# A change to a kernel

A Trainium2 kernel in raw Bass. Each change is traced through the code before it is run; then its result is given, and at the end why.

## The inputs

From the reference program:

~~~python
D_MODEL = 1024
BATCH = 1
SEQ = 2048
DEPTH = 1
HEAD_DIM = 64
ATTN_GROUPS = ((128, 1), (512, 4), (2048, 16))
N_ATTN_GROUPS = len(ATTN_GROUPS)
HEADS_PER_GROUP = 8
N_ATTN_HEADS = N_ATTN_GROUPS * HEADS_PER_GROUP
ATTN_OUT_WIDTH = HEADS_PER_GROUP * HEAD_DIM
QKV_WIDTH = 3 * N_ATTN_HEADS * HEAD_DIM
BLOCK = 128
REL_BUCKETS = 32
REL_MAX_DIST = 2048
SSM_WIDTH = D_MODEL // 2
SSM_GROUP = 16
SSM_GROUPS = SSM_WIDTH // SSM_GROUP
SSM_STATE = 64
IN_WIDTH = QKV_WIDTH + SSM_WIDTH + 2 * D_MODEL
N_EXPERTS = 32
TOP_K = 4
D_FF = D_MODEL
SWIGLU_LIMIT = 7.0
SWIGLU_ALPHA = 1.702
EPS = 1e-6
kernel_name = "hybrid_dilated_attn_s5_moe_block"
~~~

The reference program's inputs, by name, type and shape:

~~~text
x: float32 [1, 2048, 1024]
g_mix: float32 [1, 1024]
w_in: float32 [1, 1024, 7168]
q_gain: float32 [1, 3, 64]
k_gain: float32 [1, 3, 64]
rel_bias: float32 [32, 24]
ssm_a_re: float32 [1, 32, 64]
ssm_a_im: float32 [1, 32, 64]
ssm_log_dt: float32 [1, 32]
ssm_b_re: float32 [1, 32, 64, 16]
ssm_b_im: float32 [1, 32, 64, 16]
ssm_c_re: float32 [1, 32, 16, 64]
ssm_c_im: float32 [1, 32, 16, 64]
ssm_d: float32 [1, 512]
w_glu: float32 [1, 512, 512]
b_glu: float32 [1, 512]
w_attn_proj: float32 [1, 512, 1024]
w_ssm_proj: float32 [1, 512, 1024]
w_out: float32 [1, 1024, 1024]
g_ffn: float32 [1, 1024]
w_router: float32 [1, 1024, 32]
b_router: float32 [1, 32]
w_gate_up: float32 [1, 32, 1024, 2048]
b_gate_up: float32 [1, 32, 2048]
w_down: float32 [1, 32, 1024, 1024]
b_down: float32 [1, 32, 1024]
~~~

## The kernel

This version passes the check below. Parts that the changes do not touch are left out, as marked.

~~~python
import math
from contextlib import ExitStack
import numpy as np
import concourse.bass as bass
from concourse import mybir
ALU = mybir.AluOpType
ACT = mybir.ActivationFunctionType
AX = mybir.AxisListType
F32 = mybir.dt.float32
F32R = mybir.dt.float32r
I32 = mybir.dt.int32
U32 = mybir.dt.uint32
ds = bass.ds
P = 128
D = 1024
KD = D // P
S = 2048
NT = S // P
DH = 64
GROUPS = ((128, 1), (512, 4), (2048, 16))
HG = 8
AW = HG * DH
NFT = AW // P
QKV = 3 * len(GROUPS) * AW
EPS = 1e-6
CH = 512
# ... lines 27 to 33 left out
SG, SC, SN = 32, 16, 64
# ... lines 35 to 52 left out
class Tools:
# ... lines 54 to 61 left out
    def sem(self, name):
        self.taken.append(self.nc.alloc_semaphore(f"{self.tag}_{name}"))
        return self.taken[-1]
    def give_back(self):
        for sem in self.cleared:
            self.nc.release_semaphore(sem)
        Tools.used = Tools.used + self.taken
    def clear_used(self, pool):
        for sem in Tools.used:
            pool.sem_clear(sem)
        self.cleared, Tools.used = Tools.used, []
    def sems(self, names):
        return [self.sem(n) for n in names.split()]
class Steps:
    def __init__(self, eng, sem, base=0):
        self.eng, self.sem, self.base, self.n = eng, sem, base, 0
    def __call__(self, ins):
        self.n += 1
        ins.then_inc(self.sem, 1)
        self.eng.wait_ge(self.sem, self.base + self.n)
def stop_until(eng, sem, value, tick):
    eng.wait_ge(sem, value)
# ... lines 84 to 86 left out
def make_constants(nc, ident, upper, ones):
    with ExitStack() as ctx:
        t_ = Tools(nc, ctx, "cst")
        filled, made = t_.sems("filled made")
# ... lines 91 to 102 left out
def project(nc, x, g_row, w_in, ident, ssm, rel_bias, onehot, prm, rho, s5_d, rows_d, rep_d, u_d, qkv_d, gate_d,
            pads, fills, sums_d, comb_d, early, rows0):
    XR, RAW, RING, OR, KH = 3, 5, 6, 4, KD // 2
    NJ, NQ = CH // P, 7
# ... lines 107 to 119 left out
    COPY, Q, GATE = "copy", "q", "gate"
    qkv = lambda g, i: ((i * NG + g) * AW, (g, i))
    gate = lambda n: (QKV + SW + n * AW, n)
    mats = [(COPY, (QKV, None), qkv(0, 2)), (COPY, qkv(1, 2), qkv(2, 2)), (GATE, gate(0), gate(1)), (GATE, gate(2), gate(3))]
    mats += [(Q, qkv(g, 0), qkv(g, 1)) for g in range(NG)]
    A11, A12, S2, S3, A22, S1, S4 = range(7)
    A21 = S4
    T1, T3, T4, T2 = range(4)
    plain = [(A11, ("w", 0, 0), True, None), (A12, ("w", 1, 0), False, "all"),
             (A11, ("w", 0, 1), True, None), (A12, ("w", 1, 1), False, "all"),
             (A21, ("w", 0, 0), True, None), (A22, ("w", 1, 0), False, "all"),
             (A21, ("w", 0, 1), True, None), (A22, ("w", 1, 1), False, "all")]
    plain_to = (None, (0, 0), None, (1, 0), None, (0, 1), None, (1, 1))
    seven = [(A11, ("w", 0, 0), True, "c1"), (A12, ("w", 1, 0), True, "c11"), (S2, ("t", T2), False, "u2"),
             (S3, ("t", T3), False, "u3"), (A22, ("t", T4), False, "all"), (S1, ("t", T1), True, "c22"),
             (S4, ("w", 1, 1), False, "c12")]
    seven_to = (None, (0, 0), None, None, (0, 1), (1, 1), (1, 0))
    prods = []
    for half, order in ((0, (0, 1, 2, 3, 4, 5, 6)), (1, (1, 4, 5, 0, 6, 2, 3))):
        for q in order:
            direct = (half, q) == (0, 0)
            for (o, b, start, post), to in zip(plain if direct else seven, plain_to if direct else seven_to):
                prods.append((half, q, o, b, start, post, to))
    NX = len(prods)
    NSTEP = NX * NJ
    NS = NX * KH
    act_post, dve_post, bank_free, outs, out_of, readers, last_use = {}, {}, {}, [], {}, {}, {}
    seen, before_u, u_read = {}, {}, {}
    for g in range(NSTEP):
        (half, q, o, b, start, post, to), j = prods[g // NJ], g % NJ
        bank = 4 + j % 2 if post == "c11" else j
        bank_free[g] = seen.get(bank)
        if post in ("c1", "u2", "u3", "all"):
            act_post[g] = len(act_post) + 1
            seen[bank] = ("act", act_post[g])
            if post != "all":
                before_u[g] = u_read.get(("b" if post == "u2" else "a", j))
        elif post:
            dve_post[g] = len(dve_post) + 1
            seen[bank] = ("dve", dve_post[g])
            u_read["b" if post == "c12" else "a", j] = dve_post[g]
        if to is not None:
            out_of[g] = len(outs)
            outs.append((g, mats[q][0], mats[q][1 + to[0]], half, to[1], j))
        last_use[half, o, j] = g
    u_ready = {g: act_post[g - NJ * {"c11": 1, "c22": 2, "c12": 4}[prods[g // NJ][5]]] for g in dve_post}
    q_no = {e: n for n, e in enumerate(e for e, v in enumerate(outs) if v[1] == Q)}
    g_no = {e: n for n, e in enumerate(e for e, v in enumerate(outs) if v[1] == GATE and v[0] in dve_post)}
    FIRST = NJ * len(plain)
    BASE = FIRST + 5 * NJ * len(seven)
    SECOND = BASE + NJ * len(seven)
    blocks_, block_at = [], {}
    for b in range(2 * NJ):
        blocks_ += [(0, A11 if b < NJ else A21, b % NJ), (0, A12 if b < NJ else A22, b % NJ)]
    NB0 = len(blocks_)
    for o in range(7):
        for j in range(NJ):
            block_at[BASE + NJ * o + NJ + 1 + j] = len(blocks_)
            blocks_.append((1, o, j))
    NB1 = len(blocks_)
    needs = {}
    for i, (half, o, j) in enumerate(blocks_):
        uses = [g for g in range(NSTEP) if g % NJ == j and prods[g // NJ][0] == half and prods[g // NJ][2] == o
]
        needs[uses[0]] = i + 1
    SUMMED = ((S1, A21, A22, ALU.add), (S2, S1, A11, ALU.subtract), (S3, A11, A21, ALU.subtract), (S4, A12, S2, ALU.subtract))
    sum_needs = {FIRST + NJ * o: 2 * n + 2 for n, (o, _, _, _) in enumerate(SUMMED)}
    sum_ops_at = {}
    for n in range(8 * len(SUMMED)):
        sum_ops_at.setdefault(17 + n * 2 // 3, []).append(n)
    sum_high_at = {18 + n * 2 // 3: 2 * (n // 8) + n % 8 // 3 for n in range(8 * len(SUMMED)) if n % 8 in (2, 5)}
    buffer_free = [None] * NB0
    for half, o, j in blocks_[NB0:]:
        buffer_free.append(max(g for g in range(NSTEP) if g % NJ == j and prods[g // NJ][0] == 0 and prods[g // NJ][2] == o) + 1)
    LOAD_AT = {1: 3, 2: 4, 3: 5, 5: 6, 10: 7}
# ... lines 195 to 202 stand in the diff
    PADS_AT = range(ZERO + 6, TABLES, 7)
    def at(m, t):
        return round((m * NT + t) * NSTEP / (14 * NT))
    REP_AT = [at(BIAS + 1, 4) + 5 * n for n in range(16)]
    last_u = max(e for e, v in enumerate(outs) if v[1] == COPY and v[2][1] is None)
    U_AT = outs[last_u][0] + 12
    with ExitStack() as ctx:
        t_ = Tools(nc, ctx, "prj")
        ah, al = ([t_.sb(f"{n}{o}", [P, KH, CH], F32R) for o in range(7)] for n in ("ah", "al"))
        raw = [rows0[:, r * AW:(r + 1) * AW] for r in range(3)] + [t_.sb(f"raw{r}", [P, AW])[:, :] for r in range(3, RAW)]
        wh, wl = (t_.sb(n, [P, RING, AW], F32R) for n in ("wh", "wl"))
        ua, ub = ([t_.sb(f"{n}{j}", [P, AW]) for j in range(NJ)] for n in ("ua", "ub"))
        wt = early[:, :].rearrange("p (n w) -> p n w", n=4)
        xt = [t_.sb(f"x{r}", [P, D]) for r in range(XR)]
        gb = t_.sb("gb", [P, D])
        sq = t_.sb("sq", [P, AW])
        ot = [t_.sb(f"o{r}", [P, AW]) for r in range(OR)]
        pr, pi, rr, ri, br, bi, cr, ci = (t_.sb(n, [P, PAIRS, w]) for n, w in prm)
        fst = t_.sb("fst", [2 * SC, W + SC])
        dsk = t_.sb("dsk", [2 * SC, PAIRS])
        ss = t_.sb("ss", [P, 4])
        ms, rms, rstd = (t_.sb(n, [P, 2]) for n in ("ms", "rms", "rstd"))
        hss, hms, hrms, hrstd = (t_.sb(n, [P, 2, HG]) for n in ("hss", "hms", "hrms", "hrstd"))
        pt = [t_.ps(f"t{h}") for h in range(2)]
        po = [t_.ps(f"p{n}") for n in range(6)]
        x_in = [t_.sem(f"x_in{r}") for r in range(XR)]
        raw_in = [t_.sem(f"raw_in{r}") for r in range(RAW)]
        o_out = [t_.sem(f"o_out{r}") for r in range(OR)]
        block_in = [t_.sem(f"block_in{r}") for r in range(4)]
        u_lead, map_lead = t_.sems("u_lead map_lead")
        (g_in, ss_ready, ms_ready, rms_ready, rstd_ready, h_ready, turned, high_ready, low_ready, wh_ready, wl_ready,
         w_free, mm, act_done, dve_done, gated, q_done, summed, sq_ready, hss_ready, hms_ready, hrms_ready,
         hrstd_ready) = t_.sems(
            "g_in ss_ready ms_ready rms_ready rstd_ready h_ready turned high_ready low_ready wh_ready wl_ready "
            "w_free mm act_done dve_done gated q_done summed sq_ready hss_ready hms_ready hrms_ready hrstd_ready")
        (sum_in, sum_step, sum_ready, sum_out, comb_ready, comb_out, a12_out, blk_step, blk_sum, blk_high,
         blk_ready) = t_.sems("sum_in sum_step sum_ready sum_out comb_ready comb_out a12_out blk_step blk_sum blk_high blk_ready")
        tab_out = [t_.sem(f"tab_out{z}") for z in range(2)]
        zeroed, pads_out = t_.sems("zeroed pads_out")
        (prm_in, dt_ready, step, decay_known, rho_ready, tab_ready, hot_in, negated, rows_mm, rows_saved,
         rows_out, rep_out) = t_.sems("prm_in dt_ready step decay_known rho_ready tab_ready hot_in negated rows_mm rows_saved "
                             "rows_out rep_out")
        cpad_out = [t_.sem(f"cpad_out{z}") for z in range(2)]
        (c_in, step_p, blocks_ready, cpad_ready, inm_ready, in_turned, first_mm, inT_saved, first_saved, inT_out,
         first_out, step_f) = t_.sems("c_in step_p blocks_ready cpad_ready inm_ready in_turned first_mm inT_saved first_saved inT_out "
                              "first_out step_f")
        def place(t, at, *shape):
            n = int(np.prod(shape))
            v = t[:, at:at + n]
            return v if len(shape) == 1 else v.rearrange("p (a b) -> p a b", b=shape[1])
        vv = [place(xt[0], 2 * PAIRS * n, 2 * PAIRS) for n in range(16)]
        lr, li, dt, lre = (place(xt[0], 512 + PAIRS * n, PAIRS) for n in range(4))
        turn_r, turn_i = ([place(xt[0], 576 + PAIRS * (2 * l + r), PAIRS) for l in range(7)] for r in range(2))
        pw = [place(xt[1], PAIRS * 8 * n, PAIRS, 8) for n in range(4)]
        t16 = [place(xt[1], 512 + PAIRS * SC * n, PAIRS, SC) for n in range(2)]
        br0, bi0 = (place(gb, PAIRS * SC * n, PAIRS, SC) for n in range(2))
        tabs = [[place(t, BP * NC * r, BP, NC) for r in range(2)] for t in (xt[2], gb)]
        tt4 = [place(xt[1], BP * NC // 2 * n, BP, NC // 2) for n in range(4)]
        rel = xt[0][0:BUCKETS + 1, 0:NG * HG]
        hot = [t[0:BUCKETS + 1, at:at + STEPS_W] for t, at in ((xt[0], 128), (xt[1], 0), (xt[1], 512))]
        rows = [t[0:HG, at:at + STEPS_W] for t, at in ((xt[2], 0), (xt[2], 512), (gb, 0))]
        cpad = [place(xt[z], 0, 2, OM) for z in range(2)]
        ctmp = [place(xt[z], 2 * OM, TS + 1, SC) for z in range(2)]
        bblk = [place(xt[z], 3 * OM, 2, 2 * SC) for z in range(2)]
        inm = [place(xt[2], 2 * W * z, 2, W) for z in range(2)]
        itmp = [place(gb, W * n, TS, SC) for n in range(2)]
        inT = place(gb, 2 * W, 2 * KT, P)
        first_ = fst[:, 0:W]
        skip = fst[:, W:W + SC]
        pair_at = {at(CONST + p // 4, CONST_AT[p % 4]): p for p in range(PAIRS)}
        store_map_at = {at(CONST + p // 4, CONST_AT[p % 4] + 1): p for p in range(PAIRS)}
        store_pair_at = {at(CONST + p // 4, CONST_AT[p % 4] + 2): p for p in range(PAIRS)}
        def xbuf(n):
            return n % XR if n < 2 * NJ else (n - 2 * NJ) % 2
        def x_value(n):
            return 16 * sum(xbuf(i) == xbuf(n) for i in range(n + 1))
        def block_buf(i):
            n = (i - NB0) % 4
            return wt[:, n, :], block_in[n], 16 * ((i - NB0) // 4) + 16
        def splits_at(g):
            x, j = divmod(g, NJ)
            if x + 1 == NX:
                return []
            s = (x + 1) * KH
            return ([], [s], [s + 1], [s + 2, s + 3])[j]
        def u_of(g):
            return (ub if prods[g // NJ][5] in ("u2", "c12") else ua)[g % NJ]
        def bank(g):
            return po[4 + g % NJ % 2 if prods[g // NJ][5] == "c11" else g % NJ]
        with nc.Block() as block:
            @block.gpsimd
            def _(pool):
# ... lines 295 to 301 stand in the diff
                    go_sum(pool.tensor_tensor(b22, b22, b11, ALU.subtract))
                    pool.tensor_tensor(b21, b21, b22, ALU.subtract).then_inc(sum_ready, 1)
                def row_sums(n):
                    xl, xu, z = xt
                    lo, hi = slice(0, AW), slice(AW, D)
                    pool.wait_ge(h_ready, 2 * NJ + 2 * n + 2)
                    pool.tensor_tensor(z[:, lo], xu[:, lo], xu[:, hi], ALU.add).then_inc(comb_ready, 1)
                    pool.tensor_tensor(z[:, hi], xl[:, lo], xu[:, lo], ALU.subtract).then_inc(comb_ready, 1)
                    pool.wait_ge(comb_ready, 4 * n + 2)
                    pool.tensor_tensor(xu[:, lo], z[:, lo], xl[:, lo], ALU.subtract).then_inc(comb_ready, 1)
                    pool.wait_ge(comb_ready, 4 * n + 3)
                    pool.wait_ge(a12_out, 16 * n + 16)
                    pool.tensor_tensor(xl[:, hi], xl[:, hi], xu[:, lo], ALU.subtract).then_inc(comb_ready, 1)
                for g in range(SUM_AT[-1] + 3):
                    if g - 2 in SUM_AT:
                        weight_sums(SUM_AT.index(g - 2))
                    if g - 6 in PAIR_AT:
                        row_sums(PAIR_AT.index(g - 6))
                    if g == ZERO:
                        pool.wait_ge(comb_out, stored[NJ])
                        pool.memset(xt[2][:, :], 0.0).then_inc(zeroed, 1)
                go = Steps(pool, step_p)
                def outer(dst, power, factor, p, n):
                    return pool.tensor_tensor(dst[:, 0:n, :], power[:, p, 0:n].unsqueeze(2).to_broadcast([P, n, SC]),
                                              factor[:, p, :].unsqueeze(1).to_broadcast([P, n, SC]), ALU.mult)
                def output_map(p):
                    z = p % 2
                    if p >= 2:
                        pool.wait_ge(cpad_out[z], 16 * (p // 2))
                        pool.wait_ge(first_mm, p - 1)
                    flat = lambda t: t.rearrange("p j c -> p (j c)")
                    outer(ctmp[0], pr, cr, p, TS + 1)
                    go(outer(ctmp[1], pi, ci, p, TS + 1))
                    go(pool.tensor_tensor(cpad[z][:, 0, :], flat(ctmp[0]), flat(ctmp[1]), ALU.subtract))
                    outer(ctmp[0], pi, cr, p, TS + 1)
                    go(outer(ctmp[1], pr, ci, p, TS + 1))
                    pool.tensor_tensor(cpad[z][:, 1, :], flat(ctmp[0]), flat(ctmp[1]), ALU.add).then_inc(cpad_ready, 1)
                    pool.wait_ge(cpad_ready, p + 1)
                def input_map(p):
                    z = p % 2
                    if p >= 2:
                        pool.wait_ge(in_turned, p - 1)
                    flat = lambda t: t.rearrange("p j c -> p (j c)")
                    outer(itmp[0], rr, br, p, TS)
                    go(outer(itmp[1], ri, bi, p, TS))
                    go(pool.tensor_tensor(inm[z][:, 0, :], flat(itmp[0]), flat(itmp[1]), ALU.subtract))
                    outer(itmp[0], rr, bi, p, TS)
                    go(outer(itmp[1], ri, br, p, TS))
                    pool.tensor_tensor(inm[z][:, 1, :], flat(itmp[0]), flat(itmp[1]), ALU.add).then_inc(inm_ready, 1)
                    pool.wait_ge(inm_ready, p + 1)
                pool.wait_ge(c_in, 48)
                pool.wait_ge(rows_out, 16 * NG)
                for p in range(PAIRS):
                    output_map(p)
                    input_map(p)
            @block.sync
            def _(sp):
                def load_slice(s):
                    x, kk = divmod(s, KH)
                    half, q, o, b, _, _, _ = prods[x]
                    if s >= RAW:
                        sp.wait_ge(wl_ready, s - RAW + 1)
                    if b[0] == "w":
                        k, col = b[1] * KH + kk, mats[q][1 + b[2]][0]
# ... lines 366 to 372 stand in the diff
                    if n < 2 * NJ:
                        b = n
                        if b >= XR:
                            sp.wait_ge(turned, 2 * (b - XR) + 2)
                    else:
                        pair, upper = divmod(n - 2 * NJ, 2)
                        b = 2 * NJ + upper * NJ + pair
                    sp.dma_start(xt[xbuf(n)][:, :], x[b * P:(b + 1) * P, :]).then_inc(x_in[xbuf(n)], 16)
                def load_pair(n):
                    if n == 0:
                        sp.wait_ge(blk_ready, 2 * len(SUMMED))
                    else:
                        sp.wait_ge(comb_out, stored[n])
                    load_x(2 * NJ + 2 * n)
                    load_x(2 * NJ + 2 * n + 1)
                def store_rows_of(n):
                    xl, xu, z = xt
                    lo, hi = slice(0, AW), slice(AW, D)
                    sp.wait_ge(h_ready, 2 * NJ + 2 * n + 2)
                    sp.dma_start(comb_d[n, A12], xl[:, hi]).then_inc(a12_out, 16)
                    sp.dma_start(comb_d[n, A11], xl[:, lo]).then_inc(comb_out, 16)
                    sp.dma_start(comb_d[n, A22], xu[:, hi]).then_inc(comb_out, 16)
                def store_row_sums(n):
                    xl, xu, z = xt
                    lo, hi = slice(0, AW), slice(AW, D)
                    for i, (o, src) in enumerate(((S1, z[:, lo]), (S3, z[:, hi]), (S2, xu[:, lo]), (S4, xl[:, hi]))):
                        sp.wait_ge(comb_ready, 4 * n + i + 1)
                        sp.dma_start(comb_d[n, o], src).then_inc(comb_out, 16)
# ... lines 401 to 425 stand in the diff
                def load_maps():
                    sp.wait_ge(comb_out, stored[NJ])
                    for dst, src in ((lr, a_re), (li, a_im), (br0, b_re), (bi0, b_im)):
                        sp.dma_start(dst, src).then_inc(prm_in, 16)
                    for h in range(2):
                        sp.dma_start(dt[SN * h:SN * (h + 1), :], on_rows(log_dt[h], SN)).then_inc(prm_in, 16)
                def store_table(b):
                    sp.wait_ge(tab_ready, b + 1)
                    for r in range(2):
                        sp.dma_start(tab_d[:, r, b * BP:(b + 1) * BP, :], tabs[b % 2][r]).then_inc(tab_out[b % 2], 16)
                def load_rows():
                    for z in range(2):
                        sp.wait_ge(tab_out[z], 16 * PAIRS // BP)
                    sp.dma_start(rel[0:BUCKETS, :], rel_bias).then_inc(hot_in, 16)
                    for g in range(NG):
                        sp.dma_start(hot[g], onehot[:, g, :]).then_inc(hot_in, 16)
                def store_map(p):
                    sp.wait_ge(cpad_ready, p + 1)
                    sp.dma_start(cpad_d[:, p, :, :], cpad[p % 2]).then_inc(cpad_out[p % 2], 16)
                def store_pair(p):
                    sp.wait_ge(inT_saved, p + 1)
                    sp.dma_start(inT_d[:, p, :, :], inT).then_inc(inT_out, 16)
                    sp.wait_ge(first_saved, p + 1)
                    sp.dma_start(first_d[:, p, :], first_).then_inc(first_out, 16)
                def store_rows():
                    sp.wait_ge(rows_saved, NG)
                    for g in range(NG):
                        sp.dma_start(rows_d[g * HG:(g + 1) * HG, :], rows[g]).then_inc(rows_out, 16)
                load_x(0)
                load_slice(0)
                load_slice(1)
                load_x(1)
                load_slice(2)
                load_slice(3)
                load_x(2)
                load_slice(KH)
                loaded = KH + 1
                for g in range(NSTEP):
                    if g in LOAD_AT:
                        load_x(LOAD_AT[g])
                    ahead = min(NS, (g // NJ + 1) * KH + RAW + (0, 0, 1, 2)[g % NJ])
                    while loaded < ahead:
                        load_slice(loaded)
                        loaded += 1
                    if g - 5 in SUM_AT:
                        store_sums(SUM_AT.index(g - 5))
                    if g - 6 in PAIR_AT:
                        store_rows_of(PAIR_AT.index(g - 6))
                    if g - 9 in PAIR_AT:
                        store_row_sums(PAIR_AT.index(g - 9))
                    if g in PAIR_AT:
                        load_pair(PAIR_AT.index(g))
                    if g in SUM_AT:
                        load_sums(SUM_AT.index(g))
                    if g + 4 in block_at:
                        load_block(block_at[g + 4])
                    if g == LOAD_MAPS:
                        load_maps()
                        for dst, src in ((cr, c_re), (ci, c_im)):
                            sp.dma_start(dst[:, :, :], src).then_inc(c_in, 16)
                        sp.dma_start(dsk[:, :], d_skip).then_inc(c_in, 16)
                    if g in PADS_AT[:len(pads)]:
                        if g == PADS_AT[0]:
                            sp.wait_ge(zeroed, 1)
                        sp.dma_start(pads[PADS_AT.index(g)], xt[2][:, :]).then_inc(pads_out, 16)
                    if g == PADS_AT[len(pads)]:
                        for dst, src in fills:
                            sp.dma_start(dst, src).then_inc(pads_out, 16)
                    if g in store_map_at:
                        store_map(store_map_at[g])
                    if g in store_pair_at:
                        store_pair(store_pair_at[g])
                    if g in (TABLES + 9, TABLES + 16, TABLES + 23, TABLES + 30):
# ... lines 499 to 503 left out
                    if g in REP_AT:
                        n = REP_AT.index(g) * P // len(REP_AT)
# ... lines 506 to 528 left out
            def _(pe):
# ... lines 530 to 538 left out
                def turn_block(i):
                    src, sem, value = block_buf(i)
                    pe.wait_ge(sem, value)
# ... lines 542 to 564 left out
                for g in range(NSTEP):
# ... lines 566 to 573 left out
                    if g in sum_needs:
                        pe.wait_ge(blk_ready, sum_needs[g])
# ... lines 576 to 579 left out
                    for kk in range(KH):
                        s = x * KH + kk
                        if g == 0 and kk == KH // 2:
# ... lines 583 to 586 left out
                        if mats[q][0] == GATE:
                            cols = slice(j * P, (j + 1) * P)
                            pairs = ((w[:, cols], h[:, kk, :]), (w[:, cols], l[:, kk, :]), (wlow[:, cols], h[:, kk, :]))
                        else:
                            toks = slice(j * P, (j + 1) * P)
                            pairs = ((h[:, kk, toks], w), (h[:, kk, toks], wlow), (l[:, kk, toks], w))
                        for n, (lhs, rhs) in enumerate(pairs):
                            last = pe.matmul(bank(g)[:, :], lhs, rhs, start=(start and kk == 0 and n == 0),
                                             stop=(kk == KH - 1 and n == 2), skip_group_check=True)
                        if kk == KH - 1:
                            last.then_inc(mm, 1)
                        elif j == NJ - 1:
# ... lines 599 to 612 left out
            def _(act):
                act.dma_start(gb[:, :], on_rows(g_row, P)).then_inc(g_in, 16)
                def square(n):
# ... lines 616 to 618 left out
                    for h in range(2):
                        if n or h:
                            act.wait_ge(ss_ready, 2 * n + h)
                        act.activation(sq[:, :], xt[xbuf(n)][:, h * AW:(h + 1) * AW], ACT.Square,
# ... lines 623 to 626 left out
                def high(i):
# ... lines 628 to 631 left out
                    act.activation(ah[o][:, :, j * P:(j + 1) * P], pt[i % 2][:, :].rearrange("p (k n) -> p k n", k=KH),
                                   ACT.Copy).then_inc(high_ready, 1)
                def split(s):
                    act.wait_ge(raw_in[s % RAW], 16 * (s // RAW) + 16)
                    if s >= RING:
                        x, kk = divmod(s - RING, KH)
                        if kk == KH - 1:
                            act.wait_ge(mm, x * NJ + NJ)
                        else:
                            act.wait_ge(w_free, x * (KH - 1) + kk + 1)
                    act.activation(wh[:, s % RING, :], raw[s % RAW], ACT.Copy).then_inc(wh_ready, 1)
                def sum_high(n):
                    o, kks = SUMMED[n // 2][0], slice(n % 2 * 2, n % 2 * 2 + 2)
                    act.wait_ge(blk_sum, n + 1)
                    act.activation(ah[o][:, kks, :], place(xt[n % 2], 0, KH // 2, CH), ACT.Copy).then_inc(blk_high, 1)
# ... lines 647 to 676 left out
                def store(e):
# ... lines 678 to 680 left out
                    elif e in g_no:
                        act.wait_ge(gated, g_no[e] + 1)
                    elif g in act_post:
# ... lines 684 to 690 left out
                    elif where is None:
# ... lines 692 to 716 left out
                for g in range(NSTEP + 4):
# ... lines 718 to 738 left out
                    if g - 4 in PAIR_AT:
                        n = 2 * NJ + 2 * PAIR_AT.index(g - 4)
# ... lines 741 to 750 left out
            def _(dve):
                tt, tsc, stt = dve.tensor_tensor, dve.tensor_scalar, dve.scalar_tensor_tensor
                def mean(b):
                    z = slice(b % 2, b % 2 + 1)
# ... lines 755 to 761 left out
                def normalise(b):
                    z = slice(b % 2, b % 2 + 1)
# ... lines 764 to 770 left out
                def low(i):
                    half, o, j = blocks_[i]
                    part = (slice(None), slice(None), slice(j * P, (j + 1) * P))
                    dve.wait_ge(high_ready, i + 1)
                    tt(al[o][part], pt[i % 2][:, :].rearrange("p (k n) -> p k n", k=KH), ah[o][part].bitcast(F32),
# ... lines 776 to 807 left out
                go_blk = Steps(dve, blk_step)
                def sum_op(n):
                    o, x, y, op = SUMMED[n // 8]
                    part, what = ((0, 0), (0, 1), (0, 2), (1, 0), (1, 1), (1, 2), (0, 3), (1, 3))[n % 8]
                    kks = slice(part * 2, part * 2 + 2)
# ... lines 813 to 817 left out
                    whole, top = (place(xt[i], 0, KH // 2, CH) for i in (part, 2))
                    if what == 0:
                        go_blk(tt(whole, lo(x), lo(y), op))
                    elif what == 1:
                        go_blk(tt(top, hi(x), hi(y), op))
                    elif what == 2:
                        tt(whole, whole, top, ALU.add).then_inc(blk_sum, 1)
                        dve.wait_ge(blk_sum, 2 * (n // 8) + part + 1)
                    else:
                        dve.wait_ge(blk_high, 2 * (n // 8) + part + 1)
                        tt(al[o][:, kks, :], whole, hi(o), ALU.subtract).then_inc(blk_ready, 1)
                        dve.wait_ge(blk_ready, 2 * (n // 8) + part + 1)
# ... lines 830 to 847 left out
                def maps():
                    t4 = vv[8:12]
                    one, two = slice(0, PAIRS), slice(PAIRS, 2 * PAIRS)
# ... lines 851 to 939 left out
                def table(b):
                    ct, sn = tabs[b % 2]
                    q = slice(b * BP, (b + 1) * BP)
                    if b >= 2:
                        dve.wait_ge(tab_out[b % 2], 32 * (b // 2))
                    elif b == 0:
# ... lines 946 to 965 left out
                def blocks(p):
                    for h in range(2):
                        rows, cols = slice(SN * h, SN * (h + 1)), slice(SC * h, SC * (h + 1))
                        dve.tensor_copy(bblk[p % 2][rows, 0, cols], br[rows, p, :]).then_inc(blocks_ready, 1)
                        tsc(bblk[p % 2][rows, 1, cols], bi[rows, p, :], -1.0, None, ALU.mult).then_inc(blocks_ready, 1)
# ... lines 971 to 1006 left out
                for g in range(NSTEP + 3):
# ... lines 1008 to 1025 left out
                    if g - 4 in PAIR_AT:
                        n = 2 * NJ + 2 * PAIR_AT.index(g - 4)
# ... lines 1028 to 1044 left out
def s5(nc, u_d, ident, rho, s5_d, y_out, loads, early, rows0):
# ... lines 1046 to 1051 left out
    with ExitStack() as ctx:
        t_ = Tools(nc, ctx, "s5")
# ... lines 1054 to 1060 left out
        inT = [[rows0[:, q * AW:(q + 1) * AW].rearrange("p (k r n) -> p k r n", k=KT, r=2) for q in range(BP - 1)] +
# ... lines 1062 to 1073 left out
        next_in, half_ordered = t_.sems("next_in half_ordered")
        tok_in = [None] + [t_.sem(f"tok_in{f}") for f in range(1, NB)]
        tab_in, map_in, cpad_in, f_in, y_stored = ([t_.sem(f"{n}{z}") for z in range(2)] for n in (
            "tab_in", "map_in", "cpad_in", "f_in", "y_stored"))
        (ordered, zeroed, u_turned, u8_ready, x_mm, x_saved, step_v, rotated, scanned, st_ready, y_mm, y_saved, o_turned,
         o_saved) = t_.sems(
            "ordered zeroed u_turned u8_ready x_mm x_saved step_v rotated scanned st_ready y_mm y_saved o_turned "
            "o_saved")
        with nc.Block() as block:
            @block.sync
            def _(sp):
                tokens = u_d.rearrange("(p j) c -> p j c", j=TS)
                def load_tok(f):
                    cols = slice(f * P, (f + 1) * P)
                    sp.dma_start(tok[:, :, cols], tokens[:, :, cols]).then_inc(tok_in[f], 16)
                def load_maps(b):
                    q = slice(b * BP, (b + 1) * BP)
# ... lines 1091 to 1104 left out
                def load_outputs(b):
                    q = slice(b * BP, (b + 1) * BP)
# ... lines 1107 to 1157 left out
            def _(pe):
                def turn_inputs(p):
# ... lines 1160 to 1162 left out
                    elif p == BP // 2:
# ... lines 1164 to 1171 left out
                def chunk_states(p):
                    b, q = divmod(p, BP)
                    pe.wait_ge(u8_ready, p + 1)
                    if q == 0:
                        if b % 2:
                            pe.wait_ge(map_in[1], 16 * (b // 2) + 16)
                        elif b:
# ... lines 1179 to 1183 left out
                    for r in range(2):
                        for h in range(2):
                            rows = slice(SN * h, SN * (h + 1))
# ... lines 1187 to 1270 left out
            def _(dve):
                tt, stt = dve.tensor_tensor, dve.scalar_tensor_tensor
                go = Steps(dve, step_v)
                def scan(b):
                    z = b % 2
                    ct, sn = tab[z][:, 0, :, :], tab[z][:, 1, :, :]
                    q = slice(b * BP, (b + 1) * BP)
# ... lines 1278 to 1299 left out
                    for h in range(2):
                        rows = slice(SN * h, SN * (h + 1))
# ... lines 1302 to 1338 left out
def attention(nc, qkv_d, gains, rep_d, ident, pieces, spare, early, rows0, y_src, att_d):
# ... lines 1340 to 1347 left out
    with ExitStack() as ctx:
        t_ = Tools(nc, ctx, "att")
# ... lines 1350 to 1352 left out
        blk += [spare[:, r * 3 * AW:(r + 1) * 3 * AW].rearrange("p (i n) -> p i n", i=3) for r in range(NB - 1)]
# ... lines 1354 to 1359 left out
        raw = [t_.sb(f"raw{r}", [P, 2 * AW]) for r in range(PR)]
# ... lines 1361 to 1364 left out
        blk_in = [t_.sem(f"blk_in{r}") for r in range(NB)]
        ao_out = [t_.sem(f"ao_out{z}") for z in range(AO)]
        raw_in = [t_.sem(f"raw_in{r}") for r in range(PR)]
        bias_in = [t_.sem(f"bias_in{g}") for g in range(len(GROUPS))]
        (y0_in, gain_ready, high, low, zeros, q_turned, q_ready, k_turned, k_ready, k_kept, s_mm, s_read, p_ready, t_mm, pt_ready, pv_mm,
         o_saved) = t_.sems("y0_in gain_ready high low zeros q_turned q_ready k_turned k_ready k_kept s_mm s_read p_ready t_mm "
# ... lines 1371 to 1376 left out
        with nc.Block() as block:
# ... lines 1378 to 1428 left out
            def _(pe):
# ... lines 1430 to 1464 left out
                def values(u):
# ... lines 1466 to 1470 left out
                    for e in range(2):
                        cols = slice((2 * j + e) * DH, (2 * j + e + 1) * DH)
                        for k in range(k0, 2):
                            last = pe.matmul(ob[n % 2][:, cols], ppT[u % 3][:, e, k * P:(k + 1) * P],
                                             blk[(n - 1 + k) % NB][:, 2, cols], start=(k == k0), stop=(k == 1))
# ... lines 1476 to 1478 left out
                for step in range(NU + 3):
# ... lines 1480 to 1482 left out
                    if n + 1 < NBL:
                        if j == 0:
                            turn_q(n + 1)
                        elif j == 2:
# ... lines 1487 to 1492 left out
            def _(act):
                act.wait_ge(zeros, 2)
                def save_q(n):
                    act.wait_ge(q_turned, n + 1)
                    for e in range(2):
                        rows = slice(DH * e, DH * e + DH)
# ... lines 1499 to 1562 left out
def mix(nc, ident, yT_d, att_d, gate_d, weights, b_glu, w_out, spare, early, rows0, x_rows, mixed_d):
    KA = AW // P
# ... lines 1565 to 1570 left out
    with ExitStack() as ctx:
        t_ = Tools(nc, ctx, "mix")
        ring = [t_.sb(f"ring{r}", [P, 2, CH]) for r in range(GR)]
        gh, gl, wsh, wsl, wah, wal = weights
        a_at, c_at, m_at = KA * CH, KA * CH + 2 * NG * HG * RW, KA * CH + 2 * NG * HG * RW + 2 * AW
# ... lines 1576 to 1587 left out
        comb, (m1, m2) = ([spare[:, at + n * AW:at + (n + 1) * AW] for n in range(2)] for at in (c_at, m_at))
# ... lines 1589 to 1591 left out
        ring_in = [t_.sem(f"ring_in{r}") for r in range(GR)]
        a_in = [t_.sem(f"a_in{z}") for z in range(2)]
        mx_out = [t_.sem(f"mx_out{r}") for r in range(MR)]
        (bg_in, y_in, yh_ready, yl_ready, glu_mm, sig, gated, y2h_ready, y2l_ready, step, added,
         dif_ready, w_ready, combined, turned, ah_ready, al_ready, mm, weighed_a, weighed_b, mx_ready, wo_in) = t_.sems(
            "bg_in y_in yh_ready yl_ready glu_mm sig gated y2h_ready y2l_ready step added "
            "dif_ready w_ready combined turned ah_ready al_ready mm weighed_a weighed_b mx_ready wo_in")
        with nc.Block() as block:
            @block.sync
            def _(sp):
# ... lines 1602 to 1631 left out
                for c in range(NCH):
                    for o in range(NO):
                        t = c * NO + o
                        at = LOAD_AT[c > 0]
                        if c + 1 < NCH and o in at and NBLK * (c + 1) + at.index(o) + 2 < NT:
                            load_att(NBLK * (c + 1) + at.index(o) + 2)
# ... lines 1638 to 1658 left out
            def _(pe):
# ... lines 1660 to 1700 left out
                for c in range(NCH):
                    more = c + 1 < NCH
                    for o in range(NO):
                        if c or o >= 2:
                            product(c, o, 0)
                        if more and o in TURN_AT[c > 0]:
                            turn(NBLK * (c + 1) + TURN_AT[c > 0].index(o))
# ... lines 1708 to 1782 left out
            def _(dve):
# ... lines 1784 to 1828 left out
                def save(n):
                    part_ = (slice(None), slice(None), slice(n % NBLK * P, (n % NBLK + 1) * P))
# ... lines 1831 to 1862 left out
                for c in range(NCH):
                    more = c + 1 < NCH
                    for o in range(NO):
                        n = NBLK * (c + 1)
                        at = COMBINE_AT[c > 0]
                        if more and o in at:
                            if at.index(o) == 0 or at[at.index(o) - 1] != GATED_AT[0]:
                                compare(n + at.index(o))
                            combine(n + at.index(o))
                        if more and o == SPLIT_AT[c > 0]:
                            split_y(c + 1)
                        if more and o == GATED_AT[0]:
                            compare(n + at.index(o) + 1)
# ... lines 1876 to 1883 left out
                        if more and o in TURN_AT[c > 0]:
                            save(n + TURN_AT[c > 0].index(o))
# ... lines 1886 to 1892 left out
def route(nc, x, mixed_d, w, early, g_row, w_router, b_router, ident, upper, ones, acc_d, h2_d, slots_d,
          table_d):
    with ExitStack() as ctx:
        t_ = Tools(nc, ctx, "rt")
# ... lines 1897 to 1918 left out
        both, upto, before, above = (t_.sb(n, [P, NK, NE]) for n in ("both", "upto", "before", "above"))
# ... lines 1920 to 1927 left out
        x_in = [t_.sem(f"x_in{z}") for z in range(2)]
        x1_out = [t_.sem(f"x1_out{z}") for z in range(2)]
        h2_out = [t_.sem(f"h2_out{z}") for z in range(2)]
        tick = t_.sem("tick")
        (wh_ready, wl_ready, mh_ready, ml_ready, c_in, iot, mm, x1_ready, step, ms_ready, rms_ready, h2_ready, turned, h2T_ready, lg_mm, ex_in,
         ex_ready, mask_ready, rank_mm, rank_read, pay_ready, pay_free, sc_out, cnt_mm, fin, tab_out) = t_.sems(
# ... lines 1934 to 1936 left out
        with nc.Block() as block:
# ... lines 1938 to 2092 left out
            def _(dve):
# ... lines 2094 to 2199 left out
                tsc(whole[:, :], kind[:, :], float(SIZES.index(HALF)), None, ALU.is_equal)
# ... lines 2201 to 2222 left out
def experts(nc, ident, w_gu, b_gu, w_down, b_down, h2_d, acc_d, slots_d, table_d):
    RAW = 4
    G3 = LARGE // P
    B6 = 2 * G3
    with ExitStack() as ctx:
        t_ = Tools(nc, ctx, "ex")
# ... lines 2229 to 2250 left out
        wg_in = [t_.sem(f"wg_in{r}") for r in range(RAW)]
        wd_in = [t_.sem(f"wd_in{r}") for r in range(RAW)]
        (tab_in, sl0_in, b_in, bd_in, wgh_ready, wgl_ready, wdh_ready, wdl_ready, gu_mm, down_mm, gu_read, act_ready, gate_read, sig,
         part_ready, lower, prod, at_step, turned, xh_ready, xl_ready, sl_in, g_in, cur_ready, b_ready, y_ready, y_scaled, y_out,
         y_free, pos_ready, lim_in, inside_ready, rows_in, rows_high, rows_split, own_ready, chosen_ready) = t_.sems(
# ... lines 2256 to 2258 left out
        tick = t_.sem("tick")
        first_in = [t_.sem(f"first_in{g}") for g in range(G3 - 1)]
# ... lines 2261 to 2281 left out
        with nc.Block() as block:
# ... lines 2283 to 2398 left out
            def _(pe):
# ... lines 2400 to 2409 left out
                def gate_up(i, f, size):
# ... lines 2411 to 2414 left out
                    for j in range(2):
# ... lines 2416 to 2419 left out
                        elif f:
# ... lines 2421 to 2432 left out
                def add_row(out, m, cols):
                    pe.matmul(out[0:m, :], chosen[:, 0:m], biases_[:, cols], start=False, stop=False)
                def down_product(i, f, g, ng, size):
# ... lines 2436 to 2443 left out
                    for h in range(2):
                        out, cols = down[2 * g + h], slice(h * 512, (h + 1) * 512)
                        if stacked(g, size):
                            for m, w in ((P, wdh), (P // 2, wdl)) if f == 0 else ((P // 2, wdl), (P, wdh)):
                                if f == NF - 1 and m == P and picked(size):
                                    add_row(out, P // 2, cols)
                                last = pe.matmul(out[0:m, :], ath[z][:, g * P:g * P + m], w[z][:, cols],
                                                 start=(f == 0 and m == P), stop=(f == NF - 1 and m == P))
                            continue
                        for a, w in ((ath, wdh), (ath, wdl), (atl, wdh)):
                            if f == NF - 1 and a is atl and picked(size):
                                add_row(out, P, cols)
                            last = pe.matmul(out[:, :], a[z][:, g * P:(g + 1) * P], w[z][:, cols],
# ... lines 2457 to 2478 left out
                for b in range(B6):
                    if b % 2 == 0 and b // 2 < G3 - 1:
                        pe.wait_ge(first_in[b // 2], 16)
                    elif b % 2 == 0:
# ... lines 2483 to 2570 left out
            def _(dve):
# ... lines 2572 to 2590 left out
                def save_x(i, nb, size=LARGE):
                    for b in range(nb):
                        g, h = divmod(b, 2)
                        part = (slice(None), slice(4 * h, 4 * h + 4), slice(g * P, (g + 1) * P))
# ... lines 2595 to 2597 left out
                def tile(i, size):
                    nb = 2 * -(-size // P)
                    w, tail = slice(0, size), (nb // 2 - 1) * P
# ... lines 2601 to 2606 left out
                    for f in range(NF):
# ... lines 2608 to 2641 left out
                        elif f == NF - 1:
# ... lines 2643 to 2645 left out
                def add_lower(i, nb, size):
                    for b in range(nb - 2, nb):
                        g, h = divmod(b, 2)
                        cols = slice(h * 512, (h + 1) * 512)
                        dve.wait_ge(lower, 2 * i + h + 1)
                        stt(y[0:P // 2, g, cols], down[b][P // 2:P, :], cur[0:P // 2, g, 1:2].bitcast(F32),
                            y[0:P // 2, g, cols], ALU.mult, ALU.add).then_inc(y_ready, counts_for(b, nb))
                def add_bias(i, nb, size):
# ... lines 2654 to 2656 left out
                    for b in range(nb):
                        g, h = divmod(b, 2)
                        cols = slice(h * 512, (h + 1) * 512)
                        if stacked(g, size):
                            tt(y[0:P // 2, g, cols], down[b][0:P // 2, :], bd[0:P // 2, cols], ALU.add).then_inc(lower, 1)
                        else:
                            tt(y[:, g, cols], down[b][:, :], bd[:, cols], ALU.add).then_inc(y_ready, counts_for(b, nb))
                    if stacked(nb // 2 - 1, size):
                        for b in range(nb - 2, nb):
                            g, h = divmod(b, 2)
                            cols = slice(h * 512, (h + 1) * 512)
                            dve.wait_ge(lower, 2 * i + h + 1)
                            tt(y[0:P // 2, g, cols], down[b][P // 2:P, :], y[0:P // 2, g, cols],
# ... lines 2670 to 2679 left out
def hybrid_layer(nc, a, acc_d):
    Tools.used = []
    scratch = lambda name, shape, dt=F32: nc.dram_tensor(name, list(shape), dt, kind="Internal").ap()
    u_d = scratch("u_d", [S, SW])
    qkv_d = scratch("qkv_d", [len(GROUPS), S, 3, AW])
# ... lines 2685 to 2695 left out
    sums_d = scratch("sums_d", [7, 4, KD // 2, P, AW])
    comb_d = scratch("comb_d", [NT // 4, 7, P, AW])
    with ExitStack() as outer:
# ... lines 2699 to 2701 left out
        with ExitStack() as over:
# ... lines 2703 to 2705 left out
            early, rows0 = pt.sb("early", [P, 2 * D]), pt.sb("rows0", [P, 3 * AW])
            project(nc, a["x"], a["g_mix"], a["w_in"], ident,
# ... lines 2708 to 2710 left out
                    [(slots_d, a["empty_slots"])], sums_d, comb_d, early, rows0)
# ... lines 2712 to 2718 left out
            with ExitStack() as ctx:
                KA = AW // P
# ... lines 2721 to 2742 left out
def kernel(x, g_mix, w_in, q_gain, k_gain, rel_bias, ssm_a_re, ssm_a_im, ssm_log_dt, ssm_b_re, ssm_b_im, ssm_c_re,
# ... lines 2744 to 2747 left out
    w_in0 = np.asarray(w_in)[0]
    slots = np.zeros((SLOTS, 2), np.int32)
    slots[:, 0] = S + np.arange(SLOTS) % LARGE
    arrays = {
        "x": np.asarray(x)[0], "g_mix": np.asarray(g_mix)[0], "w_in": w_in0,
# ... lines 2753 to 2776 left out
~~~

## The check

Each version is built for the chip and then run in the instruction-level simulator with its race detector on. The run must end, and the outputs must be finite and agree with the reference within bounds. A version can fail by a data race, a semaphore race, a deadlock, NaN or inf, wrong values, a read of memory that it has not written, or a refusal by the build. The simulator fills memory that was never written with NaN and refuses most reads of bytes that still belong to an earlier tile.

## Change 1, to the kernel above

~~~diff
--- before.py
+++ after.py
@@ -195,8 +195,8 @@
     NORM_AT = {1: 2, 2: 3, 6: 4, 7: 5, 9: 6, 13: 7}
     TILE_AT = {1: 2, 2: 3, 9: 4, 11: 5, 13: 6, 15: 7}
     PAIR_AT = (42, 53, 64, 75)
-    LATER = KH * (NQ - 1)
-    SUM_AT = [4 + 7 * k for k in range(LATER)] + [226 + 7 * k for k in range(KH)]
+    LATER, HW = KH * (NQ - 1), AW // 2
+    SUM_AT = [g + 3 * hf for g in [4 + 7 * k for k in range(LATER)] + [226 + 7 * k for k in range(KH)] for hf in range(2)]
     SUMS = [(q, kk) for q in (1, 2, 3, 4, 5, 6, 0) for kk in range(KH)]
     stored = [16 * 7 * n for n in range(NJ + 1)]
     LOAD_MAPS, ZERO, MAPS, TABLES = 90, 88, 94, 200
@@ -295,7 +295,8 @@
                 t_.clear_used(pool)
                 go_sum = Steps(pool, sum_step)
                 def weight_sums(k):
-                    b11, b12, b21, b22 = (wt[:, n, :] for n in range(4))
+                    cols = slice(k % 2 * HW, (k % 2 + 1) * HW)
+                    b11, b12, b21, b22 = (wt[:, n, cols] for n in range(4))
                     pool.wait_ge(sum_in, 32 * k + 32)
                     go_sum(pool.tensor_tensor(b11, b12, b11, ALU.subtract))
                     pool.tensor_tensor(b12, b22, b12, ALU.subtract).then_inc(sum_ready, 1)
@@ -366,7 +367,7 @@
                         src = w_in[k * P:(k + 1) * P, col:col + AW]
                     else:
                         if half == 0 or q == 0:
-                            sp.wait_ge(sum_out, 16 * SUMS.index((q, kk)) + 16)
+                            sp.wait_ge(sum_out, 32 * SUMS.index((q, kk)) + 32)
                         src = sums_d[q, b[1], kk]
                     sp.dma_start(raw[s % RAW], src).then_inc(raw_in[s % RAW], 16)
                 def load_x(n):
@@ -401,25 +402,26 @@
                     sp.wait_ge(a12_out, 16 * n + 16)
                     sp.sem_inc(comb_out, 16)
                 def load_sums(k):
-                    q, kk = SUMS[k]
-                    if k == LATER:
+                    q, kk = SUMS[k // 2]
+                    if k // 2 == LATER:
                         sp.wait_ge(turned, NB1)
-                    elif k:
-                        sp.wait_ge(sum_out, 16 * k)
+                    elif k >= 2:
+                        sp.wait_ge(sum_out, 16 * k - 16)
                     for which in range(2):
-                        col = mats[q][1 + which][0]
-                        sp.dma_start(wt[:, which::2, :], w_in[:, col:col + AW].rearrange(
+                        col = mats[q][1 + which][0] + k % 2 * HW
+                        sp.dma_start(wt[:, which::2, k % 2 * HW:(k % 2 + 1) * HW], w_in[:, col:col + HW].rearrange(
                             "(u k p) w -> p k u w", u=2, p=P)[:, kk, :, :]).then_inc(sum_in, 16)
                 def store_sums(k):
-                    q, kk = SUMS[k]
+                    q, kk = SUMS[k // 2]
+                    cols = slice(k % 2 * HW, (k % 2 + 1) * HW)
                     sp.wait_ge(sum_ready, 2 * k + 2)
-                    sp.dma_start(sums_d[q, :, kk].rearrange("n p w -> p n w"), wt[:, :, :]).then_inc(sum_out, 16)
+                    sp.dma_start(sums_d[q, :, kk, :, cols].rearrange("n p w -> p n w"), wt[:, :, cols]).then_inc(sum_out, 16)
                 def load_block(i):
                     half, o, j = blocks_[i]
                     dst, sem, _ = block_buf(i)
                     if i == NB0:
                         sp.wait_ge(comb_out, stored[NJ])
-                        sp.wait_ge(sum_out, 16 * LATER)
+                        sp.wait_ge(sum_out, 32 * LATER)
                     elif i >= NB0 + 4:
                         sp.wait_ge(turned, i - 3)
                     sp.dma_start(dst, comb_d[j, o]).then_inc(sem, 16)
~~~

### Trace

1. The hunks, in order.
- Constants: adds `HW` = 256. `SUM_AT` goes from 28 to 56 entries, with each old step g followed by g+3.
- `weight_sums`: works on 256 columns of `wt`, chosen by k%2. It keeps `sum_in` at 32k+32 and two increments of `sum_ready`.
- `load_slice`: its `sum_out` wait becomes 32·index+32.
- `load_sums`: takes q and kk from k//2, reloads one column half, and waits `sum_out` 16k−16 from k = 2.
- `store_sums`: stores one half, with 16 on `sum_out`.
- `load_block`: waits `sum_out` 32·LATER.

2. Schedule. KH = 4 and NQ = 7, so LATER = 24. `SUM_AT` starts 4, 7, 11, 14, 18, 21. Entries 46 and 47 are 165 and 168, entry 48 is 226, and the last entry, 55, is 250. The list is increasing without repeats, so `index` is unambiguous. The Pool loop ends at 252, which is the step where `g - 2` is 250, so the last `weight_sums(55)` runs. SP stores it at 255, below NSTEP = (50+49)·4 = 396. The counts agree.

3. Shapes. `wt[:, which::2, half]` is [128, 2, 256], and the rearranged source for one kk is [128, 2, 256]. The store source `wt[:, :, cols]` is [128, 4, 256], matching `sums_d[q, :, kk, :, cols]` turned to p n w. GpSimd still reads and writes SBUF only, and no PSUM is involved. All shapes match.

4. Does a reload overwrite a half that is still being stored? Load k reuses the half of k−2. For k = 2 the wait is `sum_out` ≥ 16, and SP has issued only store 0 (g = 9) when load 2 is reached at g = 11. Store 1 comes at g = 12. For k = 3 the wait is 32 at g = 14, with stores 0 and 1 issued. For k = 47 the wait is 736, which is 46 stores. Store k+1 is always issued after load k+2, whose wait covers store k, so outstanding stores do not mix their counts in this part. The write after read closes on `sp.wait_ge(sum_out, 16 * k - 16)`.

5. Do the blocks collide with the sums? BASE = 32 + 5·28 = 172, and the first `block_at` key is 177, so `load_block(NB0)` is at g = 173. Store 47 is at 168+5 = 173, and the `store_sums` test stands earlier in the loop body. SP therefore issues store 47 and then waits `sum_out` 768 = 16·48. It does not deadlock. Loads 48 and 49 both wait `turned` ≥ NB1, so every block has been consumed.

6. Is a slice requested before its sums are issued? The first use of sums is x = 10, s = 40. At g = 32, `ahead` is 41, so slice 40 waits 32. Stores 0 and 1 were issued by g = 12. Slice 43 is fetched at g = 36 and waits 128. Its store k = 7 is issued at 28+5 = 33. Later products need four slices per 28 steps, and the sums advance at the same pace. For q = 0 the first slice is s = 292, loaded near g = 284, after the last store at 255. No SP self-block appears.

7. `sum_in`: which increments can meet each wait? Load 0 at g = 4 issues two DMAs of 16 on it. Load 1 at g = 7 issues two more on the same semaphore. For k = 1 neither `k // 2 == LATER` nor `k >= 2` holds, so `load_sums(1)` executes no wait. Between them SP does `load_slice` work, with waits on `wl_ready`, and `load_x(6)` at g = 5. Those printed waits concern weight splitting and x blocks, and neither descends from `sum_in`.

8. Could something still force load 0 to land before load 1 starts? The only consumer is `pool.wait_ge(sum_in, 32)`. Its result reaches SP through `sum_ready`, first waited on in `store_sums(0)` at g = 9, after load 1. Both loads are on SP's queue, but the Trainium skill's DMA page says completion is not FIFO per issuing engine and that nothing orders DMAs across the 16 engines. It gives this very case: with two DMAs in flight on one semaphore, early engine completions of the later one fill the count of the earlier one. The four DMAs can raise `sum_in` to 64 in total, and 32 can be reached with part of load 0 outstanding.

9. A middle trip, to see whether this is only a start effect. Load 2 at g = 11 waits for store 0, which proves wait 32 was passed. Load k in general waits for store k−2. At k = 48 and 49 both waits are on `turned` alone, so wait 32·49 has two sources, loads 48 and 49. Before the change, load k waited for store k−1, hence for all of load k−1's increments. The value was unambiguous then. That order is gone.

10. Consequence: Pool can read `wt[:, n, 0:256]` while load 0 still writes it, so a data race also follows. Its root is the wait on `sum_in`, which the increments of a different load can satisfy.

11. `sum_ready` is incremented by Pool in program order, with SP waiting 2k+2. The first increment of pair k and the second are separated by `go_sum` waits, and the halves have disjoint bytes. `sum_step` is waited for after every step. No further fault shows there.

12. Weighing: spaces, shapes, counts and SP ordering hold. The unordered increments on `sum_in` exist from the first pair of loads on every schedule, whether or not the timing bites. The forecast is a semaphore race at Pool's first `sum_in` wait or load 1's increment, with the data race on `wt` as its shadow.

Verdict before the run: it fails with a semaphore race (chance of passing: 6 in 100).

### Result

The version failed with a semaphore race.

~~~text
SemaphoreRace: SP (I-910) increments semaphore 143:prj_sum_in from 32 to 48 and is not ordered after Pool (I-81)'s wait for it >= 32, which can be met by SP (I-902) (incremented it to 16), SP (I-903) (incremented it to 32) and also by SP (I-903) (incremented it to 32) and this update: on hardware the wait may pass after either.
~~~

## Trying a fix

Steps 7 to 9 found it: SP's I-910, from `load_sums(1)`, takes `prj_sum_in` from 32 to 48, unordered with Pool's I-81 wait for 32, meant for I-902 and I-903. Each column half needs its own semaphore and count, keeping two loads outstanding.

~~~diff
--- before.py
+++ after.py
@@ -230,4 +230,5 @@
         o_out = [t_.sem(f"o_out{r}") for r in range(OR)]
         block_in = [t_.sem(f"block_in{r}") for r in range(4)]
+        sum_in = [t_.sem(f"sum_in{z}") for z in range(2)]
         u_lead, map_lead = t_.sems("u_lead map_lead")
         (g_in, ss_ready, ms_ready, rms_ready, rstd_ready, h_ready, turned, high_ready, low_ready, wh_ready, wl_ready,
@@ -236,6 +237,6 @@
             "g_in ss_ready ms_ready rms_ready rstd_ready h_ready turned high_ready low_ready wh_ready wl_ready "
             "w_free mm act_done dve_done gated q_done summed sq_ready hss_ready hms_ready hrms_ready hrstd_ready")
-        (sum_in, sum_step, sum_ready, sum_out, comb_ready, comb_out, a12_out, blk_step, blk_sum, blk_high,
-         blk_ready) = t_.sems("sum_in sum_step sum_ready sum_out comb_ready comb_out a12_out blk_step blk_sum blk_high blk_ready")
+        (sum_step, sum_ready, sum_out, comb_ready, comb_out, a12_out, blk_step, blk_sum, blk_high,
+         blk_ready) = t_.sems("sum_step sum_ready sum_out comb_ready comb_out a12_out blk_step blk_sum blk_high blk_ready")
         tab_out = [t_.sem(f"tab_out{z}") for z in range(2)]
         zeroed, pads_out = t_.sems("zeroed pads_out")
@@ -298,5 +299,5 @@
                     cols = slice(k % 2 * HW, (k % 2 + 1) * HW)
                     b11, b12, b21, b22 = (wt[:, n, cols] for n in range(4))
-                    pool.wait_ge(sum_in, 32 * k + 32)
+                    pool.wait_ge(sum_in[k % 2], 32 * (k // 2) + 32)
                     go_sum(pool.tensor_tensor(b11, b12, b11, ALU.subtract))
                     pool.tensor_tensor(b12, b22, b12, ALU.subtract).then_inc(sum_ready, 1)
@@ -411,5 +412,5 @@
                         col = mats[q][1 + which][0] + k % 2 * HW
                         sp.dma_start(wt[:, which::2, k % 2 * HW:(k % 2 + 1) * HW], w_in[:, col:col + HW].rearrange(
-                            "(u k p) w -> p k u w", u=2, p=P)[:, kk, :, :]).then_inc(sum_in, 16)
+                            "(u k p) w -> p k u w", u=2, p=P)[:, kk, :, :]).then_inc(sum_in[k % 2], 16)
                 def store_sums(k):
                     q, kk = SUMS[k // 2]
~~~

Load k now shares a semaphore only with load k-2, and its `sum_out` wait covers store k-2, which follows Pool's wait for that load. Loads 48 and 49 come after the wait for 768 in `load_block`. One more semaphore is allocated. The remaining risk is a hidden race: stores 46 and 47, or 54 and 55, may overlap, but no printed wait asks for a count between them. Chance of passing: 86 in 100.

The patched version passed the check.

The run confirms the cure in the simulator; the patched version was not run on a chip. Both halves and the two-load overlap stay, and no extra order is added. The forecast's "shares a semaphore only with load k-2" is too narrow: load k shares it with all loads of its parity. Stores still share `sum_out`; the pass showed no fault there.

## Why change 1 failed

An increment that could also meet a wait is safe if it is ordered after the wait, or after the increments that the wait counted; load 1's was ordered after neither. The rule is that of semaphore waits, and the message applies it. Before the change `sp.wait_ge(sum_out, 16 * k)` held each load but the first and load 24 until the previous store had landed, and that store followed Pool's wait; load 24 came after `load_block`'s wait for `16 * LATER`.

A chip could be harmed (not run). The Trainium skill's DMA page reports stale data on trn2 when two DMAs in flight share a semaphore, so Pool could subtract old `wt` bytes.

The trace in hindsight. The forecast was right, by the true cause. Steps 7 and 8 decided it.

Two side claims are false. Step 6 says "Later products need four slices per 28 steps". Each `seven` group has four `"t"` products of KH = 4, so 16 sum slices, drawn from four (q, kk) pairs. The pace argument survives, since eight half-sums per 28 steps make four pairs.

Step 4 says "Store k+1 is always issued after load k+2". For k = 46 it is not: store 47 is at g = 173 and load 48 at g = 226. Stores 46 and 47 may be outstanding together, but the next `sum_out` wait, for 768, counts both.

The message settles load 0 against load 1. The overlap at later loads (step 9) was not reported on its own. The data race of step 10 follows from the same early wait, was not reported, and is absent from the patched version.

To carry over. When a change lets a second DMA load start before the consumer's wait for the first is known to have passed, check whether both loads increment the same semaphore. If they do, and nothing orders the second after the first has landed, a count short of the total of both no longer identifies which load landed, even when the two loads write disjoint bytes.
